# A change to a kernel

A Trainium2 kernel in raw Bass. Each change is traced through the code before it is run; then its result is given, and at the end why.

## The inputs

From the reference program:

~~~python
D_MODEL = 1024
BATCH = 1
SEQ = 1024
DEPTH = 1
DEC_BATCH = 1
DEC_SEQ = 32
PAST_LEN = 128
CHUNK = 64
D_POOL = 512
N_POOL_GROUPS = 4
POOL_GROUP = D_POOL // N_POOL_GROUPS
POOL_WINDOWS = (2, 4, 8, 16)
POOL_HIST = max(POOL_WINDOWS) - 1
D_CONV = 512
CONV_WIDTH = 31
CONV_HIST = CONV_WIDTH - 1
N_EXPERT_GROUPS = 4
EXPERTS_PER_GROUP = 8
TOP_K_INNER = 2
D_EXPERT = 256
IN_COLS = D_POOL + 2 * D_CONV + 2 * D_MODEL
RMS_EPS = 1e-6
LN_EPS = 1e-5
kernel_name = "gated_pool_conformer_hiermoe_stream"
_drawn_inputs = setup_inputs
def setup_inputs(seed: int = 0) -> dict:
    key = jax.random.key(seed)
    ks = jax.random.split(key, 24)
    n = lambda k, s, sc: jax.random.normal(k, s, jnp.float32) * sc
    G, E, F = N_EXPERT_GROUPS, EXPERTS_PER_GROUP, D_EXPERT
    return {
        'x_prompt': n(ks[0], (BATCH, SEQ, D_MODEL), 1.0),
        'x_sample': n(ks[1], (DEC_BATCH, DEC_SEQ, D_MODEL), 1.0),
        'state_pool': n(ks[2], (DEPTH, DEC_BATCH, POOL_HIST, D_POOL), 1.0),
        'state_conv': n(ks[3], (DEPTH, DEC_BATCH, CONV_HIST, D_CONV), 0.5),
        'g_mix': 1.0 + n(ks[4], (DEPTH, D_MODEL), 0.05),
        'w_in': n(ks[5], (DEPTH, D_MODEL, IN_COLS), D_MODEL ** -0.5),
        'w_pool_grp': n(ks[6], (DEPTH, N_POOL_GROUPS, POOL_GROUP, POOL_GROUP), POOL_GROUP ** -0.5),
        'pool_scale': 1.0 + n(ks[7], (DEPTH, D_POOL), 0.1),
        'w_pool_out': n(ks[8], (DEPTH, D_POOL, D_MODEL), D_POOL ** -0.5),
        'w_dw': n(ks[9], (DEPTH, CONV_WIDTH, D_CONV), CONV_WIDTH ** -0.5),
        'b_dw': n(ks[10], (DEPTH, D_CONV), 0.02),
        'ln_g': 1.0 + n(ks[11], (DEPTH, D_CONV), 0.05),
        'ln_b': n(ks[12], (DEPTH, D_CONV), 0.02),
        'w_conv_out': n(ks[13], (DEPTH, D_CONV, D_MODEL), D_CONV ** -0.5),
        'w_out': n(ks[14], (DEPTH, D_MODEL, D_MODEL), D_MODEL ** -0.5),
        'g_ffn': 1.0 + n(ks[15], (DEPTH, D_MODEL), 0.05),
        'w_rg': n(ks[16], (DEPTH, D_MODEL, G), D_MODEL ** -0.5),
        'b_rg': n(ks[17], (DEPTH, G), 0.01),
        'w_re': n(ks[18], (DEPTH, D_MODEL, G * E), D_MODEL ** -0.5),
        'b_re': n(ks[19], (DEPTH, G * E), 0.01),
        'w_gate': n(ks[20], (DEPTH, G, E, D_MODEL, F), D_MODEL ** -0.5),
        'w_up': n(ks[21], (DEPTH, G, E, D_MODEL, F), D_MODEL ** -0.5),
        'w_down': n(ks[22], (DEPTH, G, E, F, D_MODEL), F ** -0.5),
        'g_final': 1.0 + n(ks[23], (D_MODEL,), 0.05),
    }
def setup_inputs(seed=0):
    import zlib
    import numpy as np
    out = dict(_drawn_inputs(seed))
    spreads = {}
    factors = {'ln_b': 4.574, 'b_re': 3.455, 'b_rg': 5.94}
    for name, (base, spread) in spreads.items():
        noise = np.random.default_rng([zlib.crc32(name.encode()), seed]).standard_normal(out[name].shape)
        drawn = base * np.exp(spread * noise) if base else spread * noise
        out[name] = __import__('jax').numpy.asarray(drawn.astype(out[name].dtype))
    for name, factor in factors.items():
        out[name] = (out[name] * factor).astype(out[name].dtype)
    return out
~~~

## The kernel

This version passes the check below. Parts that the changes do not touch are left out, as marked.

~~~python
from contextlib import ExitStack
import concourse.bass as bass
from concourse import mybir
ACT = mybir.ActivationFunctionType
ALU = mybir.AluOpType
AX = mybir.AxisListType
F32 = mybir.dt.float32
F32R = mybir.dt.float32r
BF16 = mybir.dt.bfloat16
U32 = mybir.dt.uint32
I32 = mybir.dt.int32
P = 128
D = 1024
KD = D // P
SEQ = 1024
DEC = 32
LN_W = 272
T = SEQ + DEC
TILES = (T + P - 1) // P
# ... lines 20 to 34 left out
GE = G * E
F = 256
KF = F // P
NR = G + GE
CAP = 104
PASSES = (T + CAP - 1) // CAP
TOP = 2048.0
WB = 4
WHOLE = 1
PIECES = [slice(c, min(c + 2, KD)) for c in range(WHOLE, KD, 2)]
PAIRS = len(PIECES)
AHEAD = 2
SUMMED = (0, 2, 4, 6)
# ... lines 48 to 52 left out
def build(nc, I, O):
    with ExitStack() as ctx:
# ... lines 55 to 62 left out
        def at(name, shape, dt, offset):
            return nc.alloc_sbuf_tensor_at(name, shape, dt, offset=offset)
# ... lines 65 to 69 left out
        HT = KD * T
        r_h = region((2 * HT + P - DEC) * 4)
# ... lines 72 to 75 left out
        r_s = region(2 * T * 4)
# ... lines 77 to 112 left out
        x1 = at("x1", [P, TILES, D], F32, r_m)
# ... lines 114 to 128 left out
        ident = small("ident", [P, P])
# ... lines 130 to 134 left out
        sumsq = small("sumsq", [P, TILES])
        rstd = small("rstd", [P, TILES])
        eps_rms = small("eps_rms", [P, 1])
# ... lines 138 to 143 left out
        squares2 = at("squares2", [P, D], F32, r_s + 4096)
        cur = [r_wo]
        def const(name, shape, dt=F32, start=None):
            if start is not None:
                cur[0] = start
            n = 2 if dt is BF16 else 4
# ... lines 150 to 169 left out
        m1 = const("m1", N9, start=r_s + 8192)
# ... lines 171 to 173 left out
        assert cur[0] <= r_s + 8448
# ... lines 175 to 198 left out
        w_off = [r_yp, r_h, r_h + 24576, r_uv]
        wgu = [at(f"wgu{u}", [P, 2, KD, F], F32, w_off[u]) for u in range(WB)]
        wdn = [at(f"wdn{u}", [P, KF, D], F32, w_off[u] + 16384) for u in range(WB)]
        X = at("X", [P, 4, D], F32, r_h + 49152)
        Y = [at(f"Y{u}", [P, D], F32, o) for u, o in enumerate((r_uv + 24576, r_uv + 28672, r_s + 4352, r_wo))]
# ... lines 204 to 208 left out
        wgu_hi = [at(f"wgu_hi{j}", [P, 2, 2, F], F32R, (r_w + 4096, r_w + 8192, r_s, r_w + 16384)[j])[:, :, 0:PIECES[j].stop - PIECES[j].start]
                  for j in range(PAIRS)]
        where = at("where", [P, 2, TILES, CAP], BF16, r_yp + 24576)
        sg = at("sg", [P, F], F32, r_w)
# ... lines 213 to 218 stand in the diff
        yy = at("yy", [P, TILES, 2, D], F32, r_uv)
        assert r_uv + TILES * 2 * D * 4 <= r_w + 24576
        wts = const("wts", [P, TILES, 2], start=r_h + 65536)
# ... lines 222 to 225 left out
        g_now = const("g_now", [P, 4], U32)
        s_now = const("s_now", [P, WB], U32)
        np_i = const("np_i", [P, 1], I32)
# ... lines 229 to 235 stand in the diff
        s_const = sem("s_const")
        s_x = [sem(f"s_x{b}") for b in range(XS)]
        s_w = [sem(f"s_w{q}") for q in range(4)]
# ... lines 239 to 265 left out
        s_out = sem("s_out")
# ... lines 267 to 321 left out
        s_tx = sem("s_tx")
# ... lines 323 to 325 left out
        s_act = sem("s_act")
        s_prod = sem("s_prod")
        s_athi = sem("s_athi")
        s_dnhi = sem("s_dnhi")
        s_dnlo = sem("s_dnlo")
        s_down = sem("s_down")
# ... lines 332 to 334 left out
        s_f1 = sem("s_f1")
        s_gfin = sem("s_gfin")
        s_fq = sem("s_fq")
        s_fs = sem("s_fs")
        s_fr = sem("s_fr")
        s_wd = sem("s_wd")
        s_yend = sem("s_yend")
        s_ps = sem("s_ps")
        s_fa = sem("s_fa")
        s_fo = sem("s_fo")
# ... lines 345 to 354 left out
        s_yy = [sem(f"s_yy{t}") for t in range(TILES)]
# ... lines 356 to 360 left out
        def wait(eng, s, v):
            if not isinstance(v, int) or v > 0:
                eng.wait_ge(s, v)
# ... lines 364 to 380 left out
        def last(i, u):
            return isinstance(i, int) and i == GE // WB - 1 and u == WB - 1
        def ending(i, u):
            return isinstance(i, int) and i == GE // WB - 1 and u >= WB - 2
# ... lines 385 to 394 left out
        def turned(t, q, n):
# ... lines 396 to 398 left out
        GATE_C = GATE_P + D
# ... lines 400 to 408 left out
        AT_PANEL = {p: m for m, p in enumerate(PANELS)}
# ... lines 410 to 418 left out
        EV_A = {p: i + 1 for i, p in enumerate(ev_A)}
        EV_D = {p: i + 1 for i, p in enumerate(ev_D)}
# ... lines 421 to 447 left out
        def by_tile(j, a, b):
            return M[:, j, a * P:b * P].rearrange("p (t c) -> p t c", c=P)
        def m_ready(t):
# ... lines 451 to 457 stand in the diff
            return ps[:, 2 + u % 2, 0:KF * P].rearrange("p (c t) -> p c t", c=KF)[:, :, 0:CAP]
        def split_chunks(rows=P):
            return ps[:, 0:2, :].rearrange("p b (c t) -> p (b c) t", c=4)[:, WHOLE:KD, 0:CAP]
        BIAS, LN_G, LN_B, SCALE = 0, GR, 2 * GR, 3 * GR
# ... lines 462 to 465 left out
        def _(sp):
# ... lines 467 to 477 left out
            for t in range(TILES):
# ... lines 479 to 486 left out
                if t == 5:
                    for q, v in enumerate(("b_dw", "ln_g", "ln_b", "pool_scale")):
# ... lines 489 to 496 left out
            for m in range(FIRST + 1, NPAN):
                panel_load(m)
                if m == 14:
                    sp.wait_ge(s_sC, 1)
                    sp.dma_start(O["new_conv_prompt"][0, 0], conv_out[0:HIST, 0, :]).then_inc(s_tail, 16)
                    sp.dma_start(O["new_conv_sample"][0, 0], conv_out[0:HIST, 1, :]).then_inc(s_tail, 16)
                if m == 17:
                    sp.wait_ge(s_sC, 2)
                    sp.dma_start(O["new_pool_prompt"][0, 0], pool_out[0:PH, 0, :]).then_inc(s_tail, 16)
                    sp.dma_start(O["new_pool_sample"][0, 0], pool_out[0:PH, 1, :]).then_inc(s_tail, 16)
# ... lines 507 to 534 left out
            def store(i, t):
                n = P if t < TILES - 1 else LAST
                dst = O["y_prompt"][0, t * P:(t + 1) * P, :] if t < TILES - 1 else O["y_sample"][0]
                sp.wait_ge(s_fo, i + 1)
                sp.dma_start(dst, x1[0:n, t, :]).then_inc(s_out, 16)
# ... lines 540 to 542 left out
            def load(e, it, u, which, wait_used=True):
                parts = ((gate_v, wgu[u][:, 0], s_gp, PAIRS), (up_v, wgu[u][:, 1], s_gp, PAIRS), (down_v, wdn[u][:], s_down, 1))
                for n, (src, dst, s_used, each) in enumerate(parts):
                    if n not in which:
                        continue
                    if wait_used:
                        wait(sp, s_used, (it - WB + 1) * each)
                    s1 = src[e] if isinstance(e, int) else src[bass.ds(e, 1)].rearrange("a p k f -> (a p) k f")
                    sp.dma_start(dst, s1).then_inc(s_wn[u] if src is down_v else s_wl[u], 16)
# ... lines 552 to 586 left out
            sp.wait_ge(s_tx, n_pass * GE)
            sp.dma_start(g_fin_b[:], I["g_final"].partition_broadcast(P)).then_inc(s_gfin, 16)
            for u in range(WB):
                sp.wait_ge(s_ys[u], n_pass * (16 * (GE // WB)))
# ... lines 591 to 599 stand in the diff
            pool.memset(ident[:], 0.0).then_inc(s_zero, 1)
            pool.wait_ge(s_zero, 1)
            pool.affine_select(out=ident[:], in_=ident[:], compare_op=ALU.not_equal, fill=1.0,
                               base=0, pattern=[[-1, P]], channel_multiplier=1).then_inc(s_ident, 1)
            pool.memset(eps_rms[:], RMS_EPS).then_inc(s_eps, 1)
# ... lines 605 to 630 left out
            pool.tensor_scalar(thr[:], io[:, 0:PASSES - 1], float(CAP), float(CAP), ALU.mult, ALU.add)
# ... lines 632 to 637 left out
            for h in range(2):
                pool.wait_ge(s_res, (h + 1) * TILES)
                cols = slice(h * 512, (h + 1) * 512)
                pool.tensor_tensor(h2[0:LAST, 0, :].rearrange("r (c p) -> r p c", c=KD)[:, h * 64:(h + 1) * 64, :],
                                   x1[0:LAST, TILES - 1, cols].rearrange("r (p c) -> r p c", c=KD),
                                   g_ffn_b[0:LAST, cols].rearrange("r (p c) -> r p c", c=KD), ALU.mult).then_inc(s_xg8, 1)
# ... lines 644 to 679 left out
        def _(act):
# ... lines 681 to 686 left out
            def split_hi(m):
                s, K = slot_of(m), depth(m)
                act.wait_ge(s_w[s], 16 * load_count(m))
                act.activation(w_hi[s][:, 0:K], w_raw[s][:, 0:K], ACT.Copy).then_inc(s_whi, 1)
# ... lines 691 to 697 left out
            for t in range(TILES):
# ... lines 699 to 702 left out
                act.activation(squares[0:n, :], xs[0:n, t % XS, :], ACT.Square,
                               accum_out=sumsq[0:n, t:t + 1]).then_inc(s_sq, 1)
                act.wait_ge(s_sq, t + 1)
                act.activation(rstd[0:n, t:t + 1], sumsq[0:n, t:t + 1], ACT.Sqrt, scale=1.0 / D, bias=eps_rms[0:n, :]).then_inc(s_std, 1)
# ... lines 707 to 723 left out
            act.activation(grp_hi[:], grp_raw[:], ACT.Copy).then_inc(s_grphi, 1)
# ... lines 725 to 727 left out
            def diff_hi(n):
                g = GR - 1 - n
                act.wait_ge(s_diff, n + 1)
                act.activation(d_hi[:, g, :], diff[:], ACT.Copy).then_inc(s_dhi, 1)
            def group_hi(i):
                g, c = GRP[i]
                act.wait_ge(s_grp, i + 1)
                act.activation(y_hi[:, g, c * CH:(c + 1) * CH], ps[:, 6 + i % 2, 0:CH], ACT.Copy,
                               scale=vecs[:, SCALE + g:SCALE + g + 1]).then_inc(s_yhi, 1)
# ... lines 737 to 755 left out
            def ln_square(p):
                a, w = LN_PIECES[p]
                act.wait_ge(s_cen, p + 1)
                wait(act, s_qsum, p)
                act.activation(ln_sq[:, :, 0:w], C[:, :, a:a + w], ACT.Square).then_inc(s_csq, 1)
            def ln_root(p):
                w = LN_PIECES[p][1]
                act.wait_ge(s_var, p + 1)
                wait(act, s_norm, p)
                act.activation(ln_rstd[:, 0:w], ps[:, 7, 0:w], ACT.Sqrt, bias=eps_ln[:]).then_inc(s_lstd, 1)
            def swish(p):
# ... lines 767 to 769 left out
                for g in range(GR):
                    for (x, y, n) in pieces:
                        op = act.activation(C[:, g, y:y + n], C[:, g, x:x + n], ACT.Silu,
                                            scale=vecs[:, LN_G + g:LN_G + g + 1], bias=vecs[:, LN_B + g:LN_B + g + 1])
                op.then_inc(s_silu, 1)
            def m_hi(j):
                act.wait_ge(s_madd, 3 * (j + 1))
                act.activation(m_parts[:, 0, j], by_tile(j, 0, TILES - 1), ACT.Copy)
                act.activation(m_parts_end[:, 0, j], M[:, j, FULL:T], ACT.Copy).then_inc(s_mhi, 1)
            def wo_split_hi(h, q):
                act.wait_ge(s_wo[h][q], 16)
                act.activation(wo_hi[h][q][:], wo_raw[h][q][:], ACT.Copy).then_inc(s_wohi, 1)
# ... lines 782 to 828 left out
            for c in range(CHUNKS):
                act.wait_ge(s_madd, 3 * (KD - 1) + c + 1)
                a, b = M_TILES[c]
                op = act.activation(m_parts[:, 0, KD - 1, a:b], by_tile(KD - 1, a, b), ACT.Copy)
                if c == CHUNKS - 1:
                    op = act.activation(m_parts_end[:, 0, KD - 1], M[:, KD - 1, FULL:T], ACT.Copy)
# ... lines 835 to 837 left out
            def h2_turned(t):
                n = P if t < TILES - 1 else LAST
                act.wait_ge(s_h2T, t + 1)
                wait(act, s_lg, t - 1)
                for q in range(2):
                    src = ps[:, 4 + q, :].rearrange("p (k t) -> p k t", k=4)[:, :, 0:n]
                    a = act.activation(h2T[:, t % 2, 4 * q:4 * q + 4, 0:n], src, ACT.Copy)
                a.then_inc(s_h2c, 1)
            def rows_low(q):
                lo, hi = BATCHES[q]
                for k in range(2):
                    act.wait_ge(s_ek, 2 * q + k + 1)
                    act.activation(slot_rows[:, k, lo:hi, 1], Ek[:, k, lo:hi], ACT.Copy, scale=row_lo[:]).then_inc(s_lo, 1)
            for t in range(TILES):
# ... lines 852 to 855 left out
                wait(act, s_sq2, t)
                act.activation(squares2[0:n, :], x1[0:n, t, :], ACT.Square, accum_out=sumsq[0:n, t:t + 1]).then_inc(s_sq2, 1)
                act.wait_ge(s_sq2, t + 1)
                act.activation(rstd[0:n, t:t + 1], sumsq[0:n, t:t + 1], ACT.Sqrt, scale=1.0 / D,
                               bias=eps_rms[0:n, :]).then_inc(s_std2, 1)
# ... lines 861 to 864 left out
            act.activation(h2[0:LAST, 0, :], h2[0:LAST, 0, :], ACT.Copy, scale=rstd[0:LAST, TILES - 1:TILES]).then_inc(s_h2e, 1)
            def gate_hi(it, u, loads, j):
                act.wait_ge(s_wl[u], 32 * loads)
                wait(act, s_gp, (it - 1) * PAIRS + j + 1)
                act.activation(wgu_hi[j][:], wgu[u][:, :, PIECES[j], :], ACT.Copy).then_inc(s_gh, 1)
            act.wait_ge(s_h2st[1], 16 * (TILES // 2))
            act.wait_ge(s_lg, TILES)
            for j in range(PAIRS):
                act.wait_ge(s_wl[0], 32)
                act.activation(wgu_hi[j][:], wgu[0][:, :, PIECES[j], :], ACT.Copy).then_inc(s_gh, 1)
# ... lines 875 to 879 left out
                act.activation(ex[:], ex[:], ACT.Exp).then_inc(s_re, 1)
            def x_turned(it):
                act.wait_ge(s_tx, it + 1)
# ... lines 883 to 892 stand in the diff
                act.activation(Y[u][0:CAP, 0:512], ps[0:CAP, 4 + 2 * (u % 2), :], ACT.Copy).then_inc(s_yA, 1)
            def down_hi(p, i, u, halves):
                act.wait_ge(s_wn[u], 16 * (p * (GE // WB) + i + 1))
                for c in range(KF):
                    op = act.activation(halves[c][:], wdn[u][:, c, :], ACT.Copy)
                op.then_inc(s_dnhi, 1)
            def step(p, i, u):
                it = p * GE + i * WB + u
                b = u % 2
                if last(i, u):
                    act.wait_ge(s_tx, it + 1)
                    down_hi(p, i, u, end_hi)
                act.wait_ge(s_gp, (it + 1) * PAIRS)
                wait(act, s_prod, it)
                act.activation(sg[0:CAP, :], ps[0:CAP, 2 + b, 0:F], ACT.Silu).then_inc(s_sg, 1)
                if not last(i, u):
# ... lines 909 to 917 stand in the diff
                if not ending(i, u):
                    for j in range(AHEAD):
                        gate_hi(it + 2, (u + 2) % WB, p * (GE // WB) + i + (u + 2) // WB + 1, j)
            def one(p):
                if not isinstance(p, int):
# ... lines 923 to 925 left out
                if isinstance(p, int):
                    exponentials()
                for j in range(AHEAD):
                    gate_hi(p * GE + 1, 1, p * (GE // WB) + 1, j)
                groups(act, step, p)
# ... lines 931 to 937 stand in the diff
                else:
                    act.wait_ge(s_fa, ADDED.index(t) + 1)
                wait(act, s_fq, i - 1)
                act.activation(sq3[0:n, i % 2, :], total(t, n), ACT.Square, accum_out=sumsq[0:n, t:t + 1]).then_inc(s_fq, 1)
# ... lines 942 to 947 stand in the diff
                n = P if t < TILES - 1 else LAST
                dve.wait_ge(s_hhi, t + 1)
                for q in range(2):
                    d = dve.tensor_tensor(h_lo[:, 4 * q:4 * q + 4, t * P:t * P + n], turned(t, q, n),
                                          h_hi[:, 4 * q:4 * q + 4, t * P:t * P + n].bitcast(F32), ALU.subtract)
                d.then_inc(s_hlo, 1)
            def split_lo(m):
                s, K = slot_of(m), depth(m)
                dve.wait_ge(s_whi, m + 1)
                dve.tensor_tensor(w_lo[s][:, 0:K], w_raw[s][:, 0:K], w_hi[s][:, 0:K].bitcast(F32),
                                  ALU.subtract).then_inc(s_wlo, 1)
            dve.wait_ge(s_const, 16)
            for t in range(TILES):
                n = P if t < TILES - 1 else LAST
                dve.wait_ge(s_std, t + 1)
                dve.reciprocal(rstd[0:n, t:t + 1], rstd[0:n, t:t + 1]).then_inc(s_rstd, 1)
# ... lines 964 to 966 left out
                dve.scalar_tensor_tensor(out=xn[0:n, t % XN, :], in0=xs[0:n, t % XS, :], scalar=rstd[0:n, t:t + 1],
                                         in1=g_mix_b[0:n, :], op0=ALU.mult, op1=ALU.mult).then_inc(s_xn, 1)
# ... lines 969 to 978 left out
            dve.tensor_tensor(grp_lo[:], grp_raw[:], grp_hi[:].bitcast(F32), ALU.subtract).then_inc(s_grplo, 1)
            def glu(m, c):
# ... lines 981 to 986 left out
                for (a, pos, w) in runs(c, HIST):
                    op = dve.tensor_tensor(V[:, j, pos:pos + w], V[:, j, pos:pos + w], ps[:, bank_of(m, c), a:a + w], ALU.mult)
# ... lines 989 to 1005 left out
            def taps(count):
                for _ in range(count):
# ... lines 1008 to 1011 left out
                    if k == 0:
                        dve.wait_ge(s_evD, EV_D[(AT_PANEL[("ga", g)], 2)])
                        op = dve.tensor_scalar(C[:, g, :], V[:, g, 0:CWID], w_dw[:, g, 0:1], vecs[:, BIAS + g:BIAS + g + 1],
                                               ALU.mult, ALU.add)
                    else:
                        dve.wait_ge(s_conv, last_tap[g])
                        op = dve.scalar_tensor_tensor(out=C[:, g, :], in0=V[:, g, k:k + CWID], scalar=w_dw[:, g, k:k + 1],
                                                      in1=C[:, g, :], op0=ALU.mult, op1=ALU.add)
# ... lines 1020 to 1028 left out
            def pool_group(m):
# ... lines 1030 to 1037 left out
                dve.tensor_tensor(diff[:, 0:w - 1], src[:, PH:PH + w - 1], inv_cnt[:, 0:w - 1], ALU.mult).then_inc(s_pool, 1)
# ... lines 1039 to 1043 left out
                dve.scalar_tensor_tensor(out=diff[:, SEQ:T], in0=src[:, UW - DEC:UW], scalar=1.0 / w,
                                         in1=U[:, g, UW - DEC:UW], op0=ALU.mult, op1=ALU.subtract).then_inc(s_diff, 1)
            def diff_lo(n):
# ... lines 1047 to 1049 left out
                dve.tensor_tensor(d_lo[:, g, :], diff[:], d_hi[:, g, :].bitcast(F32), ALU.subtract).then_inc(s_dlo, 1)
            def group_lo(i):
                g, c = GRP[i]
                dve.wait_ge(s_yhi, i + 1)
                dve.scalar_tensor_tensor(out=y_lo[:, g, c * CH:(c + 1) * CH], in0=ps[:, 6 + i % 2, 0:CH],
                                         scalar=vecs[:, SCALE + g:SCALE + g + 1],
                                         in1=y_hi[:, g, c * CH:(c + 1) * CH].bitcast(F32),
                                         op0=ALU.mult, op1=ALU.subtract).then_inc(s_ylo, 1)
            def gated(m):
# ... lines 1059 to 1063 left out
                for c in range(CHUNKS):
                    dve.wait_ge(s_evA, EV_A[(AT_PANEL[("gp", j)], c)])
                    dve.wait_ge(s_mm, mm_count(m, c))
                    dve.tensor_tensor(M[:, j, c * CH:(c + 1) * CH], S[:, j % 2, c * CH:(c + 1) * CH],
                                      ps[:, bank_of(m, c), 0:CH], ALU.mult).then_inc(s_evD, 1)
            def merged(m):
                j = PANELS[m][1]
                for c in range(CHUNKS):
# ... lines 1072 to 1074 left out
                    dve.tensor_tensor(gc, gc, ps[:, bank_of(m, c), 0:CH], ALU.mult).then_inc(s_evD, 1)
                for c in range(CHUNKS):
                    mc = M[:, j, c * CH:(c + 1) * CH]
                    dve.wait_ge(s_evD, EV_D[(m, c)])
                    dve.tensor_tensor(mc, mc, Gc[j][:, c * CH:(c + 1) * CH], ALU.add).then_inc(s_madd, 1)
            def m_lo(j):
                dve.wait_ge(s_mhi, j + 1)
                dve.tensor_tensor(m_parts[:, 1, j], by_tile(j, 0, TILES - 1), m_parts[:, 0, j].bitcast(F32), ALU.subtract)
                dve.tensor_tensor(m_parts_end[:, 1, j], M[:, j, FULL:T], m_parts_end[:, 0, j].bitcast(F32),
                                  ALU.subtract).then_inc(s_mlo, 1)
            def wo_split_lo(h, q):
                dve.wait_ge(s_wohi, 4 * h + q + 1)
                dve.tensor_tensor(wo_lo[h][q][:], wo_raw[h][q][:], wo_hi[h][q][:].bitcast(F32), ALU.subtract).then_inc(s_wolo, 1)
            def wide(ap, w):
                return ap.unsqueeze(1).to_broadcast((P, GR, w))
            halves = [0]
            def ln_add(src, q, w, s_done):
                dve.tensor_tensor(ln_pairs[:, q, :, 0:w], src[:, 0:2], src[:, 2:4], ALU.add).then_inc(s_half, 1)
                halves[0] += 1
                dve.wait_ge(s_half, halves[0])
                dve.tensor_tensor(ln_total[:, q, 0:w], ln_pairs[:, q, 0, 0:w], ln_pairs[:, q, 1, 0:w], ALU.add).then_inc(s_done, 1)
            def ln_mean_sum(p):
# ... lines 1097 to 1100 left out
                wait(dve, s_mean, p)
                ln_add(C[:, :, a:a + w], 0, w, s_csum)
            def ln_square_sum(p):
                w = LN_PIECES[p][1]
                dve.wait_ge(s_csq, p + 1)
                wait(dve, s_var, p)
                ln_add(ln_sq[:, :, 0:w], 1, w, s_qsum)
            def ln_centre(p):
                a, w = LN_PIECES[p]
                dve.wait_ge(s_mean, p + 1)
                dve.tensor_tensor(C[:, :, a:a + w], C[:, :, a:a + w], wide(ps[:, 6, 0:w], w), ALU.subtract).then_inc(s_cen, 1)
            def ln_root_inverse(p):
                w = LN_PIECES[p][1]
                dve.wait_ge(s_lstd, p + 1)
                dve.reciprocal(ln_rstd[:, 0:w], ln_rstd[:, 0:w]).then_inc(s_lrec, 1)
# ... lines 1116 to 1118 left out
            def ln_times(p):
                a, w = LN_PIECES[p]
                dve.wait_ge(s_lrec, p + 1)
                dve.tensor_tensor(C[:, :, a:a + w], C[:, :, a:a + w], wide(ln_rstd[:, 0:w], w), ALU.mult).then_inc(s_norm, 1)
            def swish_split(p):
# ... lines 1124 to 1128 left out
                dve.tensor_tensor(a_lo[:, :, a:e], C[:, :, a:e], a_hi[:, :, a:e].bitcast(F32), ALU.subtract).then_inc(s_alo, 1)
# ... lines 1130 to 1226 left out
            def root2(t):
                n = P if t < TILES - 1 else LAST
                dve.wait_ge(s_std2, t + 1)
                dve.reciprocal(rstd[0:n, t:t + 1], rstd[0:n, t:t + 1]).then_inc(s_rs2, 1)
            def h2_tile(t):
                dve.wait_ge(s_rs2, t + 1)
                wait(dve, s_h2st[t % 2], 16 * (t // 2))
                dve.scalar_tensor_tensor(out=h2[:, t % 2, :].rearrange("r (c p) -> r p c", c=KD),
                                         in0=x1[:, t, :].rearrange("r (p c) -> r p c", c=KD), scalar=rstd[:, t:t + 1],
                                         in1=g_ffn_b[:].rearrange("r (p c) -> r p c", c=KD),
                                         op0=ALU.mult, op1=ALU.mult).then_inc(s_h2, 1)
# ... lines 1238 to 1242 left out
            def logit_row(t):
# ... lines 1244 to 1246 left out
                dve.scalar_tensor_tensor(out=L[0:n, t, :], in0=ps[0:n, 6, t * NR:(t + 1) * NR],
                                         scalar=rstd[0:n, t:t + 1], in1=b_r[0:n, :], op0=ALU.mult, op1=ALU.add).then_inc(s_lrow, 1)
# ... lines 1249 to 1288 left out
            def place(q):
# ... lines 1290 to 1293 left out
                chain(dve.tensor_tensor(tmp[:, :, 0:nb, :], Ek[:, :, lo:hi, :], ranks.unsqueeze(1).to_broadcast((P, 2, nb, GE)), ALU.mult))
                chain(dve.tensor_reduce(rank[:, :, lo:hi], tmp[:, :, 0:nb, :], AX.X, ALU.add))
                for k in range(2):
                    placed(k, lo, hi).then_inc(s_where, 1)
            for n in range(2 * TILES):
# ... lines 1299 to 1302 left out
                dve.tensor_tensor(x1[0:rows, t, h * 512:(h + 1) * 512], xr[0:rows, n % 2, :], ps[0:rows, n % 4, :],
                                  ALU.add).then_inc(s_res, 1)
                if n < 4:
                    wo_split_lo(1, n)
                if n == 6:
                    dve.wait_ge(s_rc, 16 * 6)
                    dve.tensor_tensor(w_r[:], w_r[:], g_col[:].unsqueeze(2).to_broadcast((P, KD, NR)), ALU.mult).then_inc(s_wr, 1)
# ... lines 1310 to 1331 left out
            def passes_and_weights():
                dve.tensor_tensor(dg[:], L[:, :, 0:G], b3(gmax[:], G), ALU.subtract).then_inc(s_ra, 1)
                dve.tensor_tensor(ex[:], m2[:], m1[:], ALU.subtract).then_inc(s_ra, 1)
# ... lines 1335 to 1337 left out
                chain(dve.tensor_reduce(np_f[:], ge8[:], AX.X, ALU.add))
                dve.tensor_scalar(np_i[:], np_f[:], 1.0, None, ALU.add).then_inc(s_np, 1)
                dve.wait_ge(s_re, 2)
                chain(dve.tensor_reduce(zsum[:], dg[:], AX.X, ALU.add))
                chain(dve.tensor_scalar(den[:], ex[:], 1.0, None, ALU.add))
                chain(dve.tensor_tensor(den[:], den[:], zsum[:], ALU.mult))
                chain(dve.reciprocal(wts[:, :, 0], den[:]))
                chain(dve.tensor_tensor(wts[:, :, 1], wts[:, :, 0], ex[:], ALU.mult))
            def gate_lo(it, u, j):
                dve.wait_ge(s_gh, it * PAIRS + j + 1)
                dve.tensor_tensor(wgu_lo[u][:, :, PIECES[j], :], wgu[u][:, :, PIECES[j], :], wgu_hi[j][:].bitcast(F32),
                                  ALU.subtract).then_inc(s_gl, 1)
            def x_turned(it):
                dve.wait_ge(s_xtA, it + 1)
                wait(dve, s_gp, it * PAIRS)
                dve.tensor_tensor(XT_lo[:, :, 0:CAP], split_chunks(), XT_hi[:, :, 0:CAP].bitcast(F32), ALU.subtract).then_inc(s_xtD, 1)
            def column(ap, e):
                return ap[0:CAP, e:e + 1] if isinstance(e, int) else ap[0:CAP, bass.ds(e, 1)]
            def g_column(e, u):
                dve.tensor_copy(g_now[0:CAP, u:u + 1], column(g_idx, e)).then_inc(s_gc, 1)
            def y_out(it, u, uses, e):
                dve.wait_ge(s_down, it + 1)
# ... lines 1360 to 1365 stand in the diff
                    op = dve.tensor_tensor(wdn_lo[u][:, c, :], wdn[u][:, c, :], halves[c][:].bitcast(F32), ALU.subtract)
                op.then_inc(s_dnlo, 1)
            def step(p, i, u):
                it = p * GE + i * WB + u
                b = u % 2
                if not (isinstance(i, int) and i == GE // WB - 1):
                    g_column(i * WB + u + WB, u)
                if last(i, u):
                    down_lo(it, u, end_hi)
                dve.wait_ge(s_sg, it + 1)
                wait(dve, s_tact, it)
                dve.tensor_tensor(act_out[0:CAP, :], sg[0:CAP, :], ps[0:CAP, 2 + b, F:2 * F], ALU.mult).then_inc(s_prod, 1)
                nu = (u + 1) % WB
                if not last(i, u):
# ... lines 1380 to 1390 stand in the diff
                    for j in range(AHEAD):
                        gate_lo(it + 2, (u + 2) % WB, j)
            def one(p):
# ... lines 1394 to 1398 left out
                if not isinstance(p, int):
# ... lines 1400 to 1402 left out
                slots = ps[0:CAP, FIND_BANK if isinstance(p, int) else FIND_AGAIN, 0:4 * GE]
                parts = slots.rearrange("p (h e) -> p e h", h=4)
                prep(dve.tensor_reduce(found[0:CAP, 0:WB], parts[:, 0:WB, :], AX.X, ALU.add))
                dve.tensor_scalar(g_now[0:CAP, 0:WB], found[0:CAP, 0:WB], -1.0, TOP, ALU.mult, ALU.add).then_inc(s_gc, WB)
                prep(dve.tensor_reduce(found[0:CAP, WB:GE], parts[:, WB:GE, :], AX.X, ALU.add))
                prep(dve.tensor_scalar(g_idx[0:CAP], found[0:CAP], -1.0, TOP, ALU.mult, ALU.add))
                prep(dve.tensor_scalar(s_idx[0:CAP], found[0:CAP], -2.0, 2.0 * TOP, ALU.mult, ALU.add))
                prep(dve.tensor_reduce(wrap[0:CAP], slots[:, 2 * GE:4 * GE].rearrange("p (h e) -> p e h", h=2), AX.X, ALU.add))
                prep(dve.scalar_tensor_tensor(out=s_idx[0:CAP], in0=wrap[0:CAP], scalar=0.0, in1=s_idx[0:CAP],
                                              op0=ALU.is_gt, op1=ALU.add))
                prep(dve.tensor_scalar(rank[:], rank[:], -float(CAP), None, ALU.add))
                if isinstance(p, int):
                    dve.wait_ge(s_cnt, 1)
                for half in (XT[:], XT_hi[:].bitcast(F32), XT_lo[:].bitcast(F32)):
                    prep(dve.memset(half[:, :, CAP:P], 0.0))
                if isinstance(p, int):
                    dve.wait_ge(s_h2st[0], 16 * ((TILES + 1) // 2))
                    for half in (AT_hi, AT_lo):
                        chain(dve.memset(half[:, :, CAP:P].bitcast(F32), 0.0))
# ... lines 1422 to 1424 left out
                if isinstance(p, int):
                    passes_and_weights()
                for j in range(AHEAD):
                    gate_lo(p * GE + 1, 1, j)
# ... lines 1429 to 1435 stand in the diff
                return P if t < TILES - 1 else LAST
            def add_expert(t, k, s_done):
                n = rows_of(t)
                dve.scalar_tensor_tensor(out=x1[0:n, t, :], in0=yy[0:n, t, k, :], scalar=wts[0:n, t, k:k + 1],
                                         in1=x1[0:n, t, :], op0=ALU.mult, op1=ALU.add).then_inc(s_done, 1)
            def add(t):
                dve.wait_ge(s_yy[t], 16)
                add_expert(t, 0, s_f1)
                dve.wait_ge(s_f1, ADDED.index(t) + 1)
                add_expert(t, 1, s_fa)
            def finish(t):
                i, n = TAIL.index(t), rows_of(t)
                dve.wait_ge(s_fs, i + 1)
                dve.reciprocal(rstd[0:n, t:t + 1], rstd[0:n, t:t + 1]).then_inc(s_fr, 1)
                dve.wait_ge(s_fr, i + 1)
                dve.scalar_tensor_tensor(out=x1[0:n, t, :], in0=total(t, n), scalar=rstd[0:n, t:t + 1],
                                         in1=g_fin_b[0:n, :], op0=ALU.mult, op1=ALU.mult).then_inc(s_fo, 1)
            dve.wait_ge(s_gfin, 16)
            add(TILES - 1)
            finish(TILES - 1)
            add(1)
            finish(0)
            add(3)
            finish(1)
            finish(2)
            add(5)
# ... lines 1462 to 1470 stand in the diff
                s, K = slot_of(m), depth(m)
                for k in range(K):
                    for q, (a, r) in enumerate(((w_hi, hi), (w_hi, lo), (w_lo, hi))):
# ... lines 1474 to 1476 left out
            def turn(t):
# ... lines 1478 to 1481 left out
                for k in range(KD):
                    op = pe.transpose(turned(t, k // 4, n)[:, k % 4, :], xn[0:n, t % XN, k * P:(k + 1) * P], ident[0:n, 0:n])
# ... lines 1484 to 1490 left out
            def keep_running(bank, count):
                for _ in range(count):
                    pe.matmul(ps[:, bank, 0:2 * P].rearrange("p (b t) -> p b t", b=2), ident[:],
                              ident[:].unsqueeze(1).to_broadcast((P, 2, P)), start=True, stop=True)
            pe.wait_ge(s_ident, 1)
            keep_running(7, 8)
            turn(0)
            keep_running(7, 1)
            turn(1)
            keep_running(7, 3)
            turn(2)
            keep_running(7, 4)
# ... lines 1503 to 1516 left out
            for g in range(GR):
                pe.transpose(ps[:, 6, g * P:g * P + PH], hist_in[0:PH, 0, g * P:(g + 1) * P], ident[0:PH, 0:PH])
            for g in range(GR):
                pe.transpose(ps[:, 6, g * P + 32:g * P + 32 + CW], hist_in[:, 2, g * P:(g + 1) * P], ident[0:CW, 0:CW])
            pe.transpose(ps[:, 7, 64:64 + 4 * GR], vec_in[:], ident[0:4 * GR, 0:4 * GR])
            for g in range(GR):
                op = pe.transpose(ps[:, 7, g * P:g * P + HIST], hist_in[0:HIST, 1, g * P:(g + 1) * P], ident[0:HIST, 0:HIST])
# ... lines 1524 to 1526 left out
            def tails(src, n, starts):
                for q in range(2):
                    for g in range(GR):
                        op = pe.transpose(ps[0:n, 6 + q, g * P:(g + 1) * P], src[:, g, starts[q]:starts[q] + n], ident[:])
# ... lines 1531 to 1545 left out
            def mean(p):
                w = LN_PIECES[p][1]
                pe.wait_ge(s_csum, p + 1)
                wait(pe, s_cen, p)
                pe.matmul(ps[:, 6, 0:w], ln_mean[:], ln_total[:, 0, 0:w], start=True, stop=True).then_inc(s_mean, 1)
            def variance(p):
                w = LN_PIECES[p][1]
                pe.wait_ge(s_qsum, p + 1)
                wait(pe, s_lstd, p)
# ... lines 1555 to 1584 left out
            def h2_turn(t):
                n = P if t < TILES - 1 else LAST
                pe.wait_ge(s_res, TILES + t + 1)
                wait(pe, s_h2c, t)
# ... lines 1589 to 1592 left out
            def logits(t):
# ... lines 1594 to 1600 left out
                wait(pe, s_lrow, t)
# ... lines 1602 to 1632 left out
            def out_part(n, ks):
                h, t = divmod(n, TILES)
                for k in ks:
# ... lines 1636 to 1642 left out
                    for q, (a, w) in enumerate(((hi, wo_hi), (lo, wo_hi), (hi, wo_lo))):
# ... lines 1644 to 1675 left out
            keep_running(0, 6)
            ranks(1)
            keep_running(0, 3)
# ... lines 1679 to 1682 left out
            def x_turn(it, u, quarter):
                pe.wait_ge(s_xg[u], 16 * (quarter + 1))
                wait(pe, s_xtA, it)
                wait(pe, s_xtD, it)
                for c in range(KD):
                    r = P if c == 0 else CAP
                    m = pe.transpose(ps[:, c // 4, (c % 4) * P:(c % 4) * P + r], X[0:r, u, c * P:(c + 1) * P], ident[0:r, 0:r])
                m.then_inc(s_tx, 1)
            def act_turn(it, u):
                pe.wait_ge(s_prod, it + 1)
                turned_in = act_out[0:CAP, :].rearrange("r (p c) -> r c p", c=KF)
# ... lines 1694 to 1713 stand in the diff
                both = ps[:, 2 + b, :].rearrange("p (h f) -> p h f", h=2)
                if isinstance(i, int) and i == 0 and u == 0:
                    pe.wait_ge(s_prep, (p + 1) * PREP)
                pe.wait_ge(s_xtA, it + 1)
                wait(pe, s_act, it - 1)
# ... lines 1719 to 1722 left out
                for j in range(PAIRS):
                    pe.wait_ge(s_gl, it * PAIRS + j + 1)
                    for k, c in enumerate(range(PIECES[j].start, PIECES[j].stop)):
                        for q, (a, w) in enumerate(((XT_hi, wgu_hi[j][:, :, k, :]), (XT_lo, wgu_hi[j][:, :, k, :]),
                                                    (XT_hi, wgu_lo[u][:, :, c, :]))):
                            m = pe.matmul(both, a[:, c - WHOLE, :], w, start=(c + q == 0), stop=(c == KD - 1 and q == 2))
# ... lines 1729 to 1737 stand in the diff
                else:
                    wait(pe, s_yA, p * GE)
                    for k in range(2):
                        pe.wait_ge(s_where, 2 * p + 2 + k + 1)
                        for t in range(TILES):
                            m = pe.matmul(ps[0:CAP, FIND_AGAIN, 2 * k * GE:2 * (k + 1) * GE], where[:, k, t, :],
                                          slot_rows[:, k, t].rearrange("p h e -> p (h e)"),
                                          start=(t == 0), stop=(t == TILES - 1))
# ... lines 1746 to 1752 stand in the diff
                    pe.matmul(ps[:, t + h, :], ident[:], x1[:, t, h * 512:(h + 1) * 512], start=True, stop=False)
            def experts(t):
                pe.wait_ge(s_yy[t], 16)
                for k in range(2):
                    for h in range(2):
                        m = pe.matmul(ps[:, t + h, :], w_diag[:, SUMMED.index(t), k, :], yy[:, t, k, h * 512:(h + 1) * 512],
                                      start=False, stop=(k == 1))
# ... lines 1760 to 1772 stand in the diff
_OUTS = [('y_prompt', (1, SEQ, D)), ('y_sample', (1, DEC, D)), ('new_pool_prompt', (1, 1, PH, D_POOL)),
         ('new_conv_prompt', (1, 1, HIST, D_CONV)), ('new_pool_sample', (1, 1, PH, D_POOL)),
         ('new_conv_sample', (1, 1, HIST, D_CONV))]
# ... lines 1776 to 1790 left out
~~~

## The check

Each version is built for the chip and then run in the instruction-level simulator with its race detector on. The run must end, and the outputs must be finite and agree with the reference within bounds. A version can fail by a data race, a semaphore race, a deadlock, NaN or inf, wrong values, a read of memory that it has not written, or a refusal by the build. The simulator fills memory that was never written with NaN and refuses most reads of bytes that still belong to an earlier tile.

## Change 1, to the kernel above

~~~diff
--- before.py
+++ after.py
@@ -213,6 +213,7 @@
         act_out = at("act_out", [P, F], F32, r_w + 1024)
         AT_hi = at("AT_hi", [P, KF, P], F32R, r_w + 2048)
         AT_lo = at("AT_lo", [P, KF, P], F32R, r_w + 3072)
+        end_AT = [at("end_AT_hi", [P, KF, P], F32R, r_h + 57344), at("end_AT_lo", [P, KF, P], F32R, r_h + 58368)]
         wdn_hi = [at("wdn_hi0", [P, D], F32R, r_w + 20480), at("wdn_hi1", [P, D], F32R, r_w + 12288)]
         end_hi = [at(f"end_hi{c}", [P, D], F32R, r_h + 49152 + c * 4096) for c in range(KF)]
         wdn_lo = [at(f"wdn_lo{u}", [P, KF, D], F32R, w_off[u] + 16384) for u in range(WB)]
@@ -229,7 +230,8 @@
         assert cur[0] <= r_m
         g_fin_b = at("g_fin_b", [P, D], F32, r_h + 61440)
         sq3 = at("sq3", [P, 2, D], F32, r_s)
-        w_diag = at("w_diag", [P, len(SUMMED), 2, P], F32, r_h + 57344)
+        half_sums = at("half_sums", [P, 2], F32, r_s + 8192)
+        w_diag = at("w_diag", [P, len(SUMMED) + 1, 2, P], F32, r_h + 57344)
         H2 = nc.dram_tensor("H2", (T, D), F32, kind="Internal").ap()
         YK = nc.dram_tensor("YK", (2 * T, D), F32, kind="Internal").ap()
         ps = ctx.enter_context(nc.psum_tensor("ps", [P, 8, 512], F32))
@@ -451,7 +453,9 @@
             return KD - 1 + next(c + 1 for c in range(CHUNKS) if t < M_TILES[c][1] or c == CHUNKS - 1)
         TAIL = [TILES - 1] + list(range(TILES - 1))
         LN_PIECES = [(a, min(LN_W, CWID - a)) for a in range(0, CWID, LN_W)]
-        ADDED = [t for t in TAIL if t not in SUMMED]
+        END = TAIL[-1]
+        ADDED = [t for t in TAIL[:-1] if t not in SUMMED]
+        LEFT, RIGHT = slice(0, 512), slice(512, 1024)
         def total(t, n):
             return ps[:, t:t + 2, :].rearrange("p h d -> p (h d)") if t in SUMMED else x1[0:n, t, :]
         def act_turned(u):
@@ -591,9 +595,12 @@
             for t in TAIL:
                 n = P if t < TILES - 1 else LAST
                 sp.dma_start(yy[0:n, t], YK.rearrange("(t k) d -> t k d", k=2)[t * P:t * P + n]).then_inc(s_yy[t], 16)
-            for i, t in enumerate(TAIL):
+            for i, t in enumerate(TAIL[:-1]):
                 store(i, t)
-            sp.wait_ge(s_out, 16 * TILES)
+            for h, cols in enumerate((LEFT, RIGHT)):
+                sp.wait_ge(s_fo, TILES + h)
+                sp.dma_start(O["y_prompt"][0, END * P:(END + 1) * P, cols], x1[:, END, cols]).then_inc(s_out, 16)
+            sp.wait_ge(s_out, 16 * (TILES + 1))
             sp.wait_ge(s_tail, 64)
         @block.gpsimd
         def _(pool):
@@ -883,10 +890,11 @@
                 wait(act, s_gp, it * PAIRS)
                 act.activation(XT[:, :, 0:CAP], ps[:, 0, :].rearrange("p (c t) -> p c t", c=4)[:, 0:WHOLE, 0:CAP], ACT.Copy)
                 act.activation(XT_hi[:, :, 0:CAP], split_chunks(), ACT.Copy).then_inc(s_xtA, 1)
-            def at_hi(u, it):
+            def at_hi(u, it, out):
                 act.wait_ge(s_tact, it + 1)
-                wait(act, s_down, it)
-                act.activation(AT_hi[:, :, 0:CAP], act_turned(u), ACT.Copy).then_inc(s_athi, 1)
+                if out is AT_hi:
+                    wait(act, s_down, it)
+                act.activation(out[:, :, 0:CAP], act_turned(u), ACT.Copy).then_inc(s_athi, 1)
             def y_out(it, u, uses):
                 act.wait_ge(s_down, it + 1)
                 wait(act, s_ys[u], 16 * uses)
@@ -909,9 +917,12 @@
                     x_turned(it + 1)
                     for j in range(AHEAD, PAIRS):
                         gate_hi(it + 1, (u + 1) % WB, p * (GE // WB) + i + (u + 1) // WB + 1, j)
+                if last(i, u):
+                    at_hi(u, it, end_AT[0])
                 if not (isinstance(i, int) and i == 0 and u == 0):
                     y_out(it - 1, (u - 1) % WB, p * (GE // WB) + i + (u - 1) // WB)
-                at_hi(u, it)
+                if not last(i, u):
+                    at_hi(u, it, AT_hi)
                 if not last(i, u):
                     wait(act, s_down, it)
                     down_hi(p, i, u, wdn_hi)
@@ -931,7 +942,7 @@
                 y_out(p * GE + GE - 1, WB - 1, (p + 1) * (GE // WB) - 1)
             rounds(act, one)
             act.activation(sumsq[:, 0:1], eps_rms[:], ACT.Sqrt).then_inc(s_yend, 1)
-            for i, t in enumerate(TAIL):
+            for i, t in enumerate(TAIL[:-1]):
                 n = P if t < TILES - 1 else LAST
                 if t in SUMMED:
                     act.wait_ge(s_ps, SUMMED.index(t) + 1)
@@ -942,6 +953,12 @@
                 act.wait_ge(s_fq, i + 1)
                 act.activation(rstd[0:n, t:t + 1], sumsq[0:n, t:t + 1], ACT.Sqrt, scale=1.0 / D,
                                bias=eps_rms[0:n, :]).then_inc(s_fs, 1)
+            act.wait_ge(s_fa, len(ADDED) + 1)
+            act.activation(sq3[:, 0, LEFT], x1[:, END, LEFT], ACT.Square, accum_out=half_sums[:, 0:1]).then_inc(s_fq, 1)
+            act.wait_ge(s_ps, len(SUMMED) + 1)
+            act.activation(sq3[:, 1, LEFT], ps[:, 1, :], ACT.Square, accum_out=half_sums[:, 1:2]).then_inc(s_fq, 1)
+            act.wait_ge(s_fa, len(ADDED) + 2)
+            act.activation(rstd[:, END:END + 1], sumsq[:, END:END + 1], ACT.Sqrt, scale=1.0 / D, bias=eps_rms[:]).then_inc(s_fs, 1)
         @block.vector
         def _(dve):
             def h_lo_split(t):
@@ -1360,6 +1377,10 @@
                 wait(dve, s_ys[u], 16 * uses)
                 dve.tensor_copy(s_now[0:CAP, u:u + 1], column(s_idx, e))
                 dve.tensor_copy(Y[u][0:CAP, 512:1024], ps[0:CAP, 5 + 2 * (u % 2), :]).then_inc(s_yD, 1)
+            def at_lo(u, it, parts):
+                dve.wait_ge(s_athi, it + 1)
+                dve.tensor_tensor(parts[1][:, :, 0:CAP], act_turned(u), parts[0][:, :, 0:CAP].bitcast(F32),
+                                  ALU.subtract).then_inc(s_act, 1)
             def down_lo(it, u, halves):
                 dve.wait_ge(s_dnhi, it + 1)
                 for c in range(KF):
@@ -1380,11 +1401,12 @@
                     x_turned(it + 1)
                     for j in range(AHEAD, PAIRS):
                         gate_lo(it + 1, nu, j)
+                if last(i, u):
+                    at_lo(u, it, end_AT)
                 if not (isinstance(i, int) and i == 0 and u == 0):
                     y_out(it - 1, (u - 1) % WB, p * (GE // WB) + i + (u - 1) // WB, i * WB + u - 1)
-                dve.wait_ge(s_athi, it + 1)
-                dve.tensor_tensor(AT_lo[:, :, 0:CAP], act_turned(u), AT_hi[:, :, 0:CAP].bitcast(F32),
-                                  ALU.subtract).then_inc(s_act, 1)
+                if not last(i, u):
+                    at_lo(u, it, (AT_hi, AT_lo))
                 if not last(i, u):
                     down_lo(it, u, wdn_hi)
                 if not ending(i, u):
@@ -1429,7 +1451,7 @@
                 groups(dve, step, p)
                 y_out(p * GE + GE - 1, WB - 1, (p + 1) * (GE // WB) - 1, GE - 1)
             rounds(dve, one)
-            for q, t in enumerate(SUMMED):
+            for q, t in enumerate(SUMMED + (END,)):
                 for k in range(2):
                     dve.tensor_scalar(w_diag[:, q, k, :], ident[:], wts[:, t, k:k + 1], None, ALU.mult).then_inc(s_wd, 1)
             def rows_of(t):
@@ -1462,9 +1484,21 @@
             finish(3)
             finish(4)
             finish(5)
-            add(7)
+            dve.wait_ge(s_yy[END], 16)
+            for k in range(2):
+                if k == 1:
+                    dve.wait_ge(s_f1, len(ADDED) + 1)
+                dve.scalar_tensor_tensor(out=x1[:, END, LEFT], in0=yy[:, END, k, LEFT], scalar=wts[:, END, k:k + 1],
+                                         in1=x1[:, END, LEFT], op0=ALU.mult, op1=ALU.add).then_inc((s_f1, s_fa)[k], 1)
             finish(6)
-            finish(7)
+            dve.wait_ge(s_fq, TILES + 1)
+            dve.tensor_tensor(sumsq[:, END:END + 1], half_sums[:, 0:1], half_sums[:, 1:2], ALU.add).then_inc(s_fa, 1)
+            dve.wait_ge(s_fs, TILES)
+            dve.reciprocal(rstd[:, END:END + 1], rstd[:, END:END + 1]).then_inc(s_fr, 1)
+            dve.wait_ge(s_fr, TILES)
+            for cols, half in ((LEFT, x1[:, END, LEFT]), (RIGHT, ps[:, 1, :])):
+                dve.scalar_tensor_tensor(out=x1[:, END, cols], in0=half, scalar=rstd[:, END:END + 1],
+                                         in1=g_fin_b[:, cols], op0=ALU.mult, op1=ALU.mult).then_inc(s_fo, 1)
         @block.tensor
         def _(pe):
             def product(m, c, hi, lo):
@@ -1694,20 +1728,22 @@
                 for c in range(KF):
                     m = pe.transpose(ps[:, 2 + u % 2, c * P:c * P + CAP], turned_in[:, c, :], ident[0:CAP, 0:CAP])
                 m.then_inc(s_tact, 1)
-            def down(it, u, halves):
+            def down(it, u, halves, turned, columns=(0, 1)):
+                A_hi, A_lo = turned
                 b = u % 2
                 pe.wait_ge(s_act, it + 1)
                 wait(pe, s_yA, it - 1)
                 wait(pe, s_yD, it - 1)
                 pe.wait_ge(s_dnlo, it + 1)
-                for h in range(2):
+                for h in columns:
                     cols = slice(h * 512, (h + 1) * 512)
                     for c in range(KF):
-                        for q, (a, w) in enumerate(((AT_hi, halves[c][:, cols]), (AT_lo, halves[c][:, cols]),
-                                                    (AT_hi, wdn_lo[u][:, c, cols]))):
+                        for q, (a, w) in enumerate(((A_hi, halves[c][:, cols]), (A_lo, halves[c][:, cols]),
+                                                    (A_hi, wdn_lo[u][:, c, cols]))):
                             m = pe.matmul(ps[:, 4 + 2 * b + h, :], a[:, c, :], w, start=(c + q == 0),
                                           stop=(c == KF - 1 and q == 2))
-                m.then_inc(s_down, 1)
+                if columns[-1] == 1:
+                    m.then_inc(s_down, 1)
             def step(p, i, u):
                 it = p * GE + i * WB + u
                 b = u % 2
@@ -1729,9 +1765,14 @@
                     m.then_inc(s_gp, 1)
                 if not last(i, u):
                     x_turn(it + 1, (u + 1) % WB, p * (GE // WB) + i + (u + 1) // WB)
-                if not (isinstance(i, int) and i == 0 and u == 0):
-                    down(it - 1, (u - 1) % WB, wdn_hi)
-                act_turn(it, u)
+                if last(i, u):
+                    down(it - 1, u - 1, wdn_hi, (AT_hi, AT_lo), (0,))
+                    act_turn(it, u)
+                    down(it - 1, u - 1, wdn_hi, (AT_hi, AT_lo), (1,))
+                else:
+                    if not (isinstance(i, int) and i == 0 and u == 0):
+                        down(it - 1, (u - 1) % WB, wdn_hi, (AT_hi, AT_lo))
+                    act_turn(it, u)
             def one(p):
                 if isinstance(p, int):
                     keep_running(0, 14)
@@ -1746,7 +1787,7 @@
                     m.then_inc(s_rows, 1)
                 x_turn(p * GE, 0, p * (GE // WB))
                 groups(pe, step, p)
-                down(p * GE + GE - 1, WB - 1, end_hi)
+                down(p * GE + GE - 1, WB - 1, end_hi, end_AT)
             rounds(pe, one)
             def residual(t):
                 for h in range(2):
@@ -1760,13 +1801,19 @@
                 m.then_inc(s_ps, 1)
             residual(0)
             residual(2)
-            pe.wait_ge(s_wd, 2 * len(SUMMED))
             pe.wait_ge(s_yend, 1)
-            keep_running(6, 7)
             residual(4)
             residual(6)
-            for t in SUMMED:
+            pe.wait_ge(s_wd, 2 * (len(SUMMED) + 1))
+            for t in SUMMED[:-1]:
                 experts(t)
+            pe.wait_ge(s_fo, TAIL.index(0) + 1)
+            pe.matmul(ps[:, 1, :], ident[:], x1[:, END, RIGHT], start=True, stop=False)
+            experts(SUMMED[-1])
+            pe.wait_ge(s_yy[END], 16)
+            for k in range(2):
+                m = pe.matmul(ps[:, 1, :], w_diag[:, len(SUMMED), k, :], yy[:, END, k, RIGHT], start=False, stop=(k == 1))
+            m.then_inc(s_ps, 1)
 _INS = ['x_prompt', 'x_sample', 'state_pool', 'state_conv', 'g_mix', 'w_in', 'w_pool_grp', 'pool_scale',
         'w_pool_out', 'w_dw', 'b_dw', 'ln_g', 'ln_b', 'w_conv_out', 'w_out', 'g_ffn', 'w_rg', 'b_rg', 'w_re',
         'b_re', 'w_gate', 'w_up', 'w_down', 'g_final']
~~~

### Trace

1. The hunks, in order.
   - Names: `end_AT` hi/lo, 1024 B each, at r_h+57344 and r_h+58368.
   - `half_sums` is 8 B at r_s+8192. `w_diag` grows from 4 to 5 entries at r_h+57344.
   - `END` = 7. `ADDED` excludes it. `LEFT` and `RIGHT` are column halves.
   - SP: tile 7 is stored in two halves, and `s_out` reaches 16*10.
   - ACT: `at_hi` takes an output and in the last step runs before `y_out`. The tail loop is cut to 8 tiles, then two half squares and one Sqrt.
   - DVE: `at_lo` becomes a function and in the last step runs before `y_out`. `w_diag` also covers tile 7. The tail for tile 7 is split (`s_f1`, `s_fa`, `s_fq`, `s_fs`, `s_fr`, `s_fo`).
   - PE: `down` takes parts and columns, and the last step splits down(30) around `act_turn`. The final `down` uses `end_AT`. The `s_wd` wait moves after `residual(4)` and `residual(6)`, `keep_running(6, 7)` goes, and bank 1 is reused for tile 7's right half.

2. Bytes of `end_AT`. X is at r_h+49152 with four 4096 B slots, so slot 2 is 57344..61440 and slot 3 is 61440..65536. `end_AT` occupies 57344..59392, inside X slot 2. Slot 2's last gather is read by x_turn(30), done before gate matmuls of pass item 30 could start (`pe.wait_ge(s_xtA, it + 1)`). ACT writes `end_AT[0]` after `s_tact` 32, which is later on PE. `w_diag` later overwrites those bytes. DVE does so after the last `y_out`, which waits `s_down` 32, and that increment sits on the last matmul of the final `down`. This closes.

3. Bytes of `w_diag`. Shape [P, 5, 2, 128] F32 is 5*2*128*4 = 5120 B per partition, so it spans r_h+57344..r_h+62464. Entry q=4 (`END`) starts at 57344+4096 = 61440. The context line `g_fin_b = at("g_fin_b", [P, D], F32, r_h + 61440)` is unchanged and spans 61440..65536. Entry 4 therefore lies exactly on `g_fin_b` columns 0..255. Before the change `w_diag` was 4096 B and ended at 61440.

4. Is anything ordering the two writers? SP: `sp.wait_ge(s_tx, n_pass * GE)`, then the DMA into `g_fin_b` increments `s_gfin`. DVE: after the last `y_out`, `for q, t in enumerate(SUMMED + (END,))` writes `w_diag[:, 4, 0..1, :]`. The first DVE wait on `s_gfin` is `dve.wait_ge(s_gfin, 16)`, printed after the definitions of `add` and `finish`, hence after the `w_diag` writes. The last `y_out` waits `s_down` and `s_ys[u]`, which come from PE and the scatters. Neither carries the completion of the `g_final` DMA. SP itself does not wait `s_gfin` before the `yy` loads. The Trainium skill's DMA page says that only the full completion semaphore shows data landed. Thus a DMA write and a DVE write to the same 1024 B are unordered.

5. Does either order give correct results? If the DMA lands first, `g_fin_b` columns 0..255 hold two diagonals, mostly zero, and each `finish` multiplies by them. If the DMA lands last, entry 4 is a slice of g_final, and PE's right half of tile 7 is wrong. Both orders are wrong, so the overlap is a fault on every schedule. The race is the part met at execution.

6. PE tail banks. Before, `pe.wait_ge(s_wd, ...)` preceded `residual(4)` and `residual(6)`. `s_wd` is raised by DVE after its last `y_out`, so it covered DVE's PSUM reads. Now only `pe.wait_ge(s_yend, 1)` precedes them. `s_yend` is on an ACT instruction after ACT's `y_out`, and ACT reads only banks 4+2*(u%2), that is bank 6 for u=3.
   - DVE's `y_out` for item 31 reads `ps[0:CAP, 5 + 2 * (u % 2), :]`, bank 7.
   - `residual(6)` writes banks 6 and 7.
   Does another PE wait cover it? The final `down` waits `s_yD` only to it-1 = 30, which covers items 0..29. `s_act` 32 is raised by `at_lo`, before even `y_out(30)`, since the last step now puts `at_lo` first. `s_dnlo` 32 comes earlier still. So item 30's bank 5 read is also uncovered against `residual(4)` (banks 4 and 5), and item 31's bank 7 read against `residual(6)`. The ACT lines before `s_yend` show no wait on `s_yD`. The body of `rounds` is left out, so a barrier in it cannot be excluded. On the printed lines this is a second race, of PE write against DVE read in one bank. The PSUM page says that such an overlap raises a collision.

7. `residual(0)` and `residual(2)` use banks 0..3. Bank 3 holds the last `act_turned`. DVE's read ends with `s_act` 32 and ACT's read precedes it through `s_athi`; the final `down` waits `s_act`. This closes.

8. Split `down`. For it=30, b=0: columns (0,) writes bank 4 without an increment, `act_turn(31)` writes bank 3 after `s_prod` 32, then columns (1,) writes bank 5 and raises `s_down` to 31. ACT's `at_hi` into `end_AT[0]` omits the `s_down` wait, and `AT_hi` for item 30 is not touched. `y_out(30)` waits `s_down` 31, and PE needs nothing from ACT or DVE between except `s_prod` 32. That needs `s_tact` 31 for `act_out` reuse (`wait(dve, s_tact, it)`), already met. No cycle arises.

9. Unwritten columns: `a[:, c, :]` in the final `down` uses all 128 columns of `end_AT`, but only 0:CAP are written. The memset for CAP:P covers `AT_hi` and `AT_lo` only. Columns 104..127 of `end_AT` hold X slot 2's bytes. X rows 0..103 were gathered, and x_turn reads `X[0:r]` with r=P for c=0, so it also reads partitions 104..127 over column block 0. Slot 2's bytes 0..2047 correspond to X columns 0..511 in every partition. Rows 104..127 in columns 128..511 are read nowhere in the printed lines, and whether they were written is in left-out lines. Output rows 104..127 of bank 6/7 are never read (`[0:CAP]`), so the product does not reach an output. A read of unwritten bytes is possible here but not shown.

10. Tail counts. ADDED = [8,1,3,5]. `s_f1` reaches 4 then 5. `s_fa` reaches 4, 5, then 6. ACT waits 5, then `s_ps` 5, then 6. `s_fq` is 8 after the loop and 10 after the half squares, and DVE waits TILES+1 = 10. `s_fs` and `s_fr` reach 9. `s_fo` is 8, then 9 and 10, matching SP's waits. `s_out` totals 160. The counts close.

11. Bank 1 reuse. PE waits `s_fo` 2, i.e. finish(8) and finish(0) done. finish(0) waited `s_fs` 2, so ACT's square of banks 0..1 is over. `half_sums` at r_s+8192..8200 is past `sq3` and below 8448. Each accumulation starts with `start=True`. This closes.

12. Weighing. The certain fault is the overlap of `w_diag[:, 4]` with `g_fin_b`, with no wait between the DMA write and the DVE write. The bank 5 and 7 reads against the moved residuals add a second race. A race detector meets these before the final comparison of values, so a data race is forecast, with wrong values behind it.

Verdict before the run: it fails with a data race (chance of passing: 3 in 100).

### Result

The version read memory that it had not written, or went out of bounds.

~~~text
RuntimeError: Attempt to read data for sbuf tensor end_AT_hi_206 (id: 163) accessed memory that's potentially conflicting with
  - X_185 (line 64, 
~~~

## Trying a fix

Step 9: the final `down` reads 128 columns of `end_AT_hi`; columns 104..127 still belong to `X_185`, slot 2. The cut message ends there. Zeroing both halves' padding supplies the bytes. Steps 3 and 6 hold: `w_diag` moves below `g_fin_b`, and PE waits for DVE's last PSUM read.

~~~diff
--- before.py
+++ after.py
@@ -232,5 +232,5 @@
         sq3 = at("sq3", [P, 2, D], F32, r_s)
         half_sums = at("half_sums", [P, 2], F32, r_s + 8192)
-        w_diag = at("w_diag", [P, len(SUMMED) + 1, 2, P], F32, r_h + 57344)
+        w_diag = at("w_diag", [P, len(SUMMED) + 1, 2, P], F32, r_h + 56320)
         H2 = nc.dram_tensor("H2", (T, D), F32, kind="Internal").ap()
         YK = nc.dram_tensor("YK", (2 * T, D), F32, kind="Internal").ap()
@@ -1403,4 +1403,6 @@
                         gate_lo(it + 1, nu, j)
                 if last(i, u):
+                    for half in end_AT:
+                        dve.memset(half[:, :, CAP:P].bitcast(F32), 0.0)
                     at_lo(u, it, end_AT)
                 if not (isinstance(i, int) and i == 0 and u == 0):
@@ -1803,4 +1805,5 @@
             residual(2)
             pe.wait_ge(s_yend, 1)
+            pe.wait_ge(s_wd, 1)
             residual(4)
             residual(6)
~~~

The memsets follow `s_sg` 32, hence x_turn(30), and precede the `s_act` increment that PE awaits. `w_diag` now spans r_h+56320..61440, over `end_hi` bytes whose last read precedes `s_down` 32, and ends where `g_fin_b` starts. The first `s_wd` increment follows DVE's reads of banks 5 and 7; its later increments are ordered behind it. Left-out tiles or an unseen tail race remain the risk, a modest one. Chance of passing: 84 in 100.

The patched version passed the check.

The pass confirms the three hunks together; none was tested alone, and the patched version was not run on a chip. The memsets cure the refused read, and the lower `w_diag` no longer overlaps `g_fin_b`. With `pe.wait_ge(s_wd, 1)`, `residual(4)` and `residual(6)` also wait for the first diagonal, which DVE writes after its last `y_out`. Taking only `0:CAP` columns of `end_AT` in `down`, with the output narrowed to partitions `0:CAP`, would be another place to mend the read; it was not tried.

## Why change 1 failed

The deciding rule is the check's own: it refuses bytes that belong to an earlier tile. `at_hi` and `at_lo` fill only `[:, :, 0:CAP]`, while `down` takes `a[:, c, :]`. In the passing kernel the same full-width read was protected by `for half in (AT_hi, AT_lo):` and its memset of `half[:, :, CAP:P]`. The new names got no such memset.

This read alone would not spoil a chip's result. The matmul computes `lhsT.T @ rhs`, as the Trainium skill's page "TensorE: Matmul & The Clock Gate" states, so a stationary column feeds only its own output partition. Partitions 104..127 are never copied out by `Y[u][0:CAP, ...]`, and `start=True` overwrites them later. The memsets therefore change no output and serve only to satisfy the check; the other two hunks remove faults that a chip could meet. On a chip: not run.

The trace in hindsight. Step 9 stood on the fault and set it aside: "A read of unwritten bytes is possible here but not shown." It took bytes once filled as `X` to be good enough and asked only whether rows 104..127 of `X` had been initialised. The gap is in the free dimension, on every partition. The narrow write, the full-width read and the memset of `AT_hi` and `AT_lo` only were all printed, as was the stated refusal of another tile's bytes.

Step 12 then ranked wrongly. The `w_diag` writes follow DVE's last `y_out`, which waits on the `s_down` increment of the final `down`, so the bad read comes before them.

The overlap of steps 3 to 5 is real by the addresses and gone in the patched version, where `w_diag` starts at r_h+56320. The missing order of step 6 is closed there by `pe.wait_ge(s_wd, 1)`. No run showed either as a failure.

To carry over. When a change moves an operand to a new buffer, compare the bytes written under the new name with the bytes that each instruction reads from it, and look for any padding memset that the old buffer had. Bytes left by an older tile do not count as written.
